# A change to a kernel

A Trainium2 kernel in Tile. Each change is traced through the code before it is run; then its result is given, and at the end why.

## The inputs

From the reference program:

~~~python
D_MODEL = 1024
BATCH = 1
SEQ = 256
DEPTH = 1
D_MIX = D_MODEL
MLSTM_HEADS = 4
MLSTM_DQK = D_MODEL // 16
MLSTM_DV = D_MODEL // 8
GDN_HEADS = 4
GDN_DK = D_MODEL // 8
GDN_DV = D_MODEL // 8
CONV_K = 4
CHUNK = 64
GATE_SOFTCAP = 15.0
ML_QK = MLSTM_HEADS * MLSTM_DQK
ML_V = MLSTM_HEADS * MLSTM_DV
GD_QK = GDN_HEADS * GDN_DK
GD_V = GDN_HEADS * GDN_DV
SPLIT_SIZES = (ML_QK, ML_QK, ML_V, ML_V, MLSTM_HEADS, MLSTM_HEADS,
               GD_QK, GD_QK, GD_V, GD_V, GDN_HEADS, GDN_HEADS)
SPLIT_OFFSETS = tuple(int(o) for o in np.cumsum(SPLIT_SIZES)[:-1])
D_IN_PROJ = int(sum(SPLIT_SIZES))
N_MEM = 256
XA_HEADS = 4
XA_DH = D_MODEL // XA_HEADS
N_EXPERTS = 32
TOP_K = 4
D_EXPERT = D_MODEL
SWIGLU_LIMIT = 7.0
SWIGLU_ALPHA = 1.702
MOE_BLOCK = 256
DEEPNORM_ALPHA = (2.0 * DEPTH) ** 0.25
DEEPNORM_BETA = (8.0 * DEPTH) ** -0.25
LN_EPS = 1e-5
NORM_EPS = 1e-6
kernel_name = 'hybrid_mlstm_gdn_memxattn_moe_deepnorm'
~~~

The reference program's inputs, by name, type and shape:

~~~text
x: float32 [1, 256, 1024]
mem: float32 [1, 256, 1024]
w_in: float32 [1, 1024, 3600]
mlstm_b_i: float32 [1, 4]
mlstm_b_f: float32 [1, 4]
mlstm_norm_w: float32 [1, 512]
gdn_conv_w: float32 [1, 4, 1536]
gdn_a_log: float32 [1, 4]
gdn_dt_bias: float32 [1, 4]
gdn_norm_w: float32 [1, 128]
w_out: float32 [1, 1024, 1024]
ln1_g: float32 [1, 1024]
ln1_b: float32 [1, 1024]
xa_wq: float32 [1, 1024, 1024]
xa_wk: float32 [1, 1024, 1024]
xa_wv: float32 [1, 1024, 1024]
xa_wo: float32 [1, 1024, 1024]
ln2_g: float32 [1, 1024]
ln2_b: float32 [1, 1024]
router_w: float32 [1, 1024, 32]
router_b: float32 [1, 32]
exp_w_gu: float32 [1, 32, 1024, 2048]
exp_b_gu: float32 [1, 32, 2048]
exp_w_down: float32 [1, 32, 1024, 1024]
exp_b_down: float32 [1, 32, 1024]
ln3_g: float32 [1, 1024]
ln3_b: float32 [1, 1024]
~~~

## The kernel

This version passes the check below. Parts that the changes do not touch are left out, as marked.

~~~python
import math
from contextlib import ExitStack
import concourse.bass as bass
import concourse.tile as tile
from concourse import mybir
from concourse.masks import make_identity
from concourse._compat import with_exitstack
F32 = mybir.dt.float32
F32R = mybir.dt.float32r
BF16 = mybir.dt.bfloat16
I32 = mybir.dt.int32
U32 = mybir.dt.uint32
# ... lines 13 to 15 left out
P = 128
D = 1024
KT = 8
T = 256
NH = 4
NE = 32
SLOTS = 64
ALPHA = 2.0 ** 0.25
LN_EPS = 1e-5
NORM_EPS = 1e-6
BIG = 1.0e30
OFF = 10000.0
# ... lines 28 to 34 stand in the diff
OVERFLOW_AT = 11
SLOTS2 = ("mth", "mtl", "kTh", "kTl", "vmh", "vml")
class Lanes:
    def __init__(self):
        self.now, self.lanes = 0.0, []
    def add(self, gen, delay=0.0):
        self.lanes.append([self.now + delay, gen])
    def run(self, main):
        blocked = None
        while True:
            lane = next((l for l in self.lanes if l[0] <= self.now), None)
            if lane is not None:
                self.step(lane)
            elif blocked is None or blocked():
# ... lines 49 to 66 left out
    def drain(self):
        while self.lanes:
            lane = min(self.lanes, key=lambda l: l[0])
# ... lines 70 to 84 left out
def kernel_body(
    ctx: ExitStack,
    tc: tile.TileContext,
    x, x_t, mem_t, w_in, small, mlstm_norm_w, gdn_norm_w, w_out, ln1_g, ln1_b, xa_wq, xa_wk, xa_wv, xa_wo, ln2_g, ln2_b, ln2_c,
# ... lines 89 to 92 left out
    slots=SLOTS,
):
# ... lines 95 to 97 left out
    cst = ctx.enter_context(tc.tile_pool(name="cst", bufs=1, side="left"))
    psp = ctx.enter_context(tc.tile_pool(name="psp", bufs=1, space=bass.MemoryType.PSUM))
    def psum(name):
        return psp.tile([P, 512], F32, tag="tr", name=name, bufs=2)
# ... lines 102 to 104 left out
    ident = cst.tile([P, P], F32, tag="ident", name="ident")
    make_identity(nc, ident)
    rings = [ctx.enter_context(tc.tile_pool(name="ring0", bufs=RINGS[0], side="left"))]
    taken2 = []
    def chunk(name, r=0):
        if r == 2:
            taken2.append(name)
            return at([P, 2048], SLOTS2[(len(taken2) - 1) % 6], name=name)
        return rings[r].tile([P, 2048], F32, tag=f"w{r}", name=name)
    com = ctx.enter_context(tc.tile_pool(name="com", bufs=1, side="left"))
# ... lines 115 to 118 left out
    def ct(shape, tag, dtype=F32, name=None, bufs=None):
        return com.tile(shape, dtype, tag=tag, name=name or tag, bufs=bufs)
    def wt(shape, tag, dtype=F32, name=None, bufs=None):
        return cw.tile(shape, dtype, tag=tag, name=name or tag, bufs=bufs)
    def ft(shape, tag, dtype=F32, name=None, bufs=None):
        return mix.tile(shape, dtype, tag=tag, name=name or tag, bufs=bufs)
    pin = tc.keep_in_program_order
    lanes = Lanes()
    x2d = ct([P, 2, D], "x")
# ... lines 128 to 138 stand in the diff
    nc.scalar.activation(junk0, junk0, AF.Tanh)
    pin(nc.scalar.dma_start(sml, small))
    gst = sml[:, 0:128].rearrange("p (k g c) -> p k g c", k=KT, g=4)
    convw = sml[:, 128:176].rearrange("p (j b) -> p j b", j=4)
    bcol = sml[:, 176:177]
    acol = sml[:, 177:178]
    mixed2 = wt([P, 2, D], "mixed")
# ... lines 146 to 165 stand in the diff
            if self.then is not None:
                self.then()
        def split(self, i):
            if self.parts[i] is not None:
                return
            n, w = (4, 256) if self.rows is None else (2, 512)
            both = wt([P, 2, n, w], "whl", F32R, bufs=3)
            hi, lo = both[:, 0], both[:, 1]
            src = self.tv[:, i * n:i * n + n]
            nc.scalar.activation(hi, src, AF.Copy)
            (nc.gpsimd if self.name in pool_split and i == 1 else nc.vector).tensor_sub(lo, src, hi)
            self.parts[i] = (hi, lo)
            done.add((self.name, i))
    pool_split = ("gk1", "mk0", "mq0", "gq0", "wk0", "wk1")
    def products(pieces):
        blocks, cuts = [], []
        for p in pieces:
            if p["blk"] not in blocks:
                blocks.append(p["blk"])
            if (p["blk"], p["part"]) not in cuts:
                cuts.append((p["blk"], p["part"]))
        loaded, cut, banks = [0], [0], {}
        def ahead(i):
# ... lines 189 to 192 left out
            while cut[0] < len(cuts) and cut[0] <= i + (2 if i else 1):
                blk, part = cuts[cut[0]]
                blk.split(part)
                cut[0] += 1
        for p in pieces:
            blk, i, fresh = p["blk"], cuts.index((p["blk"], p["part"])), False
            if p["ready"] is not None and not p["ready"]():
                ahead(i - 1)
                yield p["ready"]
            ahead(i)
            if p["key"] not in banks:
                banks[p["key"]], fresh = p["bank"]("pp_" + blk.name), True
            ps = banks[p["key"]]
            xh, xl = p["xs"]()
# ... lines 207 to 214 stand in the diff
                kx = k - p["kx"]
                if c is None:
                    o = ps[:, j * T:j * T + T]
                    a = (wh[:, k_, js], wl[:, k_, js], xh[:, kx, :], xl[:, kx, :])
                else:
                    o = ps
                    a = (xh[:, kx, js], xl[:, kx, js], wh[:, k_, :], wl[:, k_, :])
                nc.tensor.matmul(o, a[0], a[2], start=fresh, stop=False, skip_group_check=True)
                fresh = False
                nc.tensor.matmul(o, a[0], a[3], start=False, stop=False, skip_group_check=True)
# ... lines 225 to 234 stand in the diff
        return psp.tile([P, 512], F32, tag="pp", name=name, bufs=2)
    def sv(name):
        return psp.tile([P, 512], F32, tag="sv", name=name, bufs=4)
    def transpose_split(src, c, xs, bank=psum, qs=(0, 1), later=0.0):
        for q in qs:
            ps = bank("ps_tr")
            pv = ps.rearrange("p (k t) -> p k t", k=4)
            for i in range(4):
                k = q * 4 + i
                nc.tensor.transpose(pv[:, i, :], src[:, k * P:k * P + P], ident)
            nc.scalar.activation(xs[0][:, q * 4:q * 4 + 4, c * P:c * P + P], pv, AF.Copy)
# ... lines 246 to 248 left out
    def xs_pair(tag="xt"):
        return (ct([P, KT, T], tag + "h", F32R), ct([P, KT, T], tag + "l", F32R))
    def rsqrt(o, a, t):
        nc.vector.tensor_scalar(t.bitcast(I32), a.bitcast(I32), 1, None, ALU.logical_shift_right)
        nc.vector.tensor_scalar(o.bitcast(I32), t.bitcast(I32), -1.0, RSQRT_MAGIC, ALU.mult, ALU.add)
        for _ in range(3):
# ... lines 255 to 264 left out
    def bc2(m):
        return m.unsqueeze(1).to_broadcast([P, 2, P])
    def bc4(m):
        return m.unsqueeze(1).to_broadcast([P, NH, P])
    done = set()
    def wait(*flags):
        while not all(f in done for f in flags):
            yield 0.0, 0.4
    ti = ft([P, P], "r_f", I32, "ti")
# ... lines 274 to 312 left out
    nc.gpsimd.tensor_scalar(convw, convw, 0.5, None, ALU.mult)
    warm = sv("ps_warm")
    for _ in range(WARM):
        nc.tensor.matmul(warm[:, 0:P], ident, ident, start=True, stop=True)
    for q in range(4):
        qs = slice(2 * q, 2 * q + 2)
        pin(nc.scalar.activation(xs[0][:, qs, :], xt_in[:, qs, :], AF.Copy))
        pin(nc.vector.tensor_sub(xs[1][:, qs, :], xt_in[:, qs, :], xs[0][:, qs, :]))
# ... lines 321 to 329 stand in the diff
        pin(nc.scalar.activation(sgn[32:64], acol[32:64], AF.Exp))
        nc.vector.tensor_scalar(sgn[32:64], sgn[32:64], -1.0, None, ALU.mult)
        ps_g = psum("ps_g")
        for k in range(KT):
            for i, (a, b) in enumerate(((gph, xs[0]), (gph, xs[1]), (gpl, xs[0]))):
                nc.tensor.matmul(ps_g[:, 0:T], a[:, k].rearrange("p g c -> p (g c)"), b[:, k, :], start=(k == 0 and i == 0),
# ... lines 336 to 341 stand in the diff
        r_w = ft([64, T], "r_w")
        r_i = ft([32, T], "r_i")
        cum = ft([64, T], "cum")
# ... lines 345 to 351 stand in the diff
        yield 0.0, 1.5
        nc.scalar.activation(r_e, r_t, AF.Exp)
        nc.vector.tensor_scalar(r_w, r_e, 1.0, None, ALU.add)
        nc.scalar.activation(r_t, r_w, AF.Ln)
        nc.vector.scalar_tensor_tensor(r_e, r_w, -1.0, r_e, ALU.add, ALU.subtract)
        yield 0.0, 2.0
        nc.vector.tensor_tensor(r_t, r_t, r_e, ALU.subtract)
        nc.vector.scalar_tensor_tensor(r_t, r_f, 0.0, r_t, ALU.max, ALU.add)
        nc.vector.tensor_scalar(r_t, r_t, sgn, None, ALU.mult)
        for c in range(2):
            cs = slice(c * P, c * P + P)
            nc.vector.tensor_tensor_scan(cum[:, cs], ones_r, r_t[:, cs], 0.0, ALU.mult, ALU.add)
        nc.vector.tensor_copy(RD[32:64], cum[32:64])
        nc.vector.tensor_scalar(RC[32:64], cum[32:64, 0:P], cum[32:64, P - 1:P], -1.0, ALU.subtract, ALU.mult)
        nc.vector.scalar_tensor_tensor(RA[0:32], r_i, 15.0, cum[0:32], ALU.mult, ALU.subtract)
        nc.vector.tensor_tensor_scan(RD[0:32, 0:P], ones_r[0:32], RA[0:32, 0:P], 0.0, ALU.mult, ALU.max)
        cmi = ft([32, 1], "cmi")
        nc.vector.tensor_tensor(cmi, RD[0:32, P - 1:P], cum[0:32, P - 1:P], ALU.add)
# ... lines 370 to 376 stand in the diff
            nc.tensor.transpose(ps_c[:, c * 160:c * 160 + 64], RA[:, cs], ident[0:64, 0:64])
            nc.tensor.transpose(ps_c[:, c * 160 + 64:c * 160 + 128], RD[:, cs], ident[0:64, 0:64])
            nc.tensor.transpose(ps_c[:, c * 160 + 128:c * 160 + 160], RB[:, cs], ident[0:32, 0:32])
        nc.tensor.transpose(ps_c[:, 320:384], RC, ident[0:64, 0:64])
        nc.vector.tensor_copy(gc, ps_c[:, 0:384])
        nc.scalar.activation(kend, gc[:, 352:356], AF.Exp)
        for c in range(2):
            nc.scalar.activation(em[c], m_c[c], AF.Exp, scale=-1.0)
        nc.scalar.activation(eg1, gcum_c[1], AF.Exp)
        yield 0.7, 1.2
        done.add("gates")
# ... lines 388 to 402 left out
    def conv_silu(ps, blk, o):
        y = ft([P, T], "cv_y", bufs=2)
        s = ft([P, T], "cv_s", bufs=2)
        nc.scalar.activation(y, ps, AF.Copy, scale=convw[:, 3, blk:blk + 1])
        for sh in range(1, 4):
            nc.vector.scalar_tensor_tensor(y[:, sh:T], ps[:, 0:T - sh], convw[:, 3 - sh, blk:blk + 1], y[:, sh:T],
# ... lines 409 to 411 left out
    def post_k(hp):
        def lane(ps):
# ... lines 414 to 417 left out
            done.add(f"k{hp}")
            yield from wait("rk")
            pt = psum("ps_t")
            for j in range(2):
                nc.tensor.transpose(pt[:, j * P:j * P + P], kT[hp * 2 + j][:, 0:P], ident)
            yield 0.43, 0.2
            for j in range(2):
                h = hp * 2 + j
                nc.scalar.activation(k0[:, h, :], pt[:, j * P:j * P + P], AF.Copy, scale=kend[:, h:h + 1])
            done.add(f"kt{hp}")
        return lane
    def post_v(hp):
        def lane(ps):
# ... lines 431 to 437 left out
            yield from wait("rk")
            pt = psum("ps_t")
            ptv = pt.rearrange("p (j c f) -> p j c f", j=2, c=2)
            for j in range(2):
                for c in range(2):
                    nc.tensor.transpose(ptv[:, j, c, :], ys[j][:, c * P:c * P + P], ident)
            yield 0.86, 0.2
            for j in range(2):
                h = hp * 2 + j
                for c in range(2):
                    nc.scalar.activation(bv[c][:, h, :], ptv[:, j, c, :], AF.Copy, scale=rk[:, c, h:h + 1])
            yield 0.0, 0.8
            done.add(f"v{hp}")
        return lane
    def post_q(hp):
        def lane(ps):
            if not ps_q2:
                ps_q2.append(psum("ps_q2"))
            for j in range(2):
                h = hp * 2 + j
                conv_silu(ps[:, j * T:j * T + T], h, qT[h])
                sq = ft([P, T], "r_f", name="sq")
# ... lines 460 to 463 left out
            done.add(f"q{hp}")
            if hp == 1:
                q2 = ft([P, T], "r_f", name="q2")
                nc.vector.tensor_copy(q2, ps_q2[0][:, 0:T])
                yield 0.0, 0.6
                pt = psum("ps_t")
                for c in range(2):
                    nc.tensor.transpose(pt[:, c * P:c * P + P], q2[:, c * P:c * P + P], ident)
# ... lines 472 to 477 left out
    def gdn_prepare():
        yield from wait("gates")
        du_l, dl_l, pk_l = [], [], []
        for c in range(2):
            cs = slice(c * P, c * P + P)
            pg = sv("ps_gb")
            for h in range(NH):
                nc.tensor.matmul(pg[:, h * P:h * P + P], ident[0:64, 32 + h:33 + h].to_broadcast([64, P]), RD[:, cs],
# ... lines 486 to 489 left out
            for h in range(NH):
                gh = gcum_c[c][:, h:h + 1]
                nc.vector.scalar_tensor_tensor(dl[:, h, :], pg[:, h * P:h * P + P], gh, low_neg, ALU.subtract, ALU.subtract)
            nc.scalar.activation(dl, dl, AF.Exp, scale=-1.0)
            yield 0.0, 0.8
            for h in range(NH):
                gh = gcum_c[c][:, h:h + 1]
                nc.vector.scalar_tensor_tensor(du[:, h, :], pg[:, h * P:h * P + P], gh, up_neg, ALU.subtract, ALU.add)
# ... lines 498 to 503 left out
        yield from wait("k0", "k1")
        for c in range(2):
            cs = slice(c * P, c * P + P)
# ... lines 507 to 512 left out
            for h in range(NH):
                nc.vector.scalar_tensor_tensor(jk, pk[:, h * P:h * P + P], 1.0, ident, ALU.mult, ALU.mult,
# ... lines 515 to 525 left out
        for c in range(2):
            n4 = dl_l[c].rearrange("p (r a) s -> p r a s", a=2)
            pt = psum("ps_nt")
            for pr in range(2):
                nc.tensor.transpose(pt[:, pr * P:pr * P + P], n4[:, pr, 1, :], ident)
# ... lines 531 to 540 left out
        done.add("rk")
        yield from wait("q0", "q1")
        for h in range(NH):
            nc.gpsimd.tensor_tensor(qe[:, h, :], qe[:, h, :], qT[h][:, P:T], ALU.mult)
        for c in range(2):
            cs = slice(c * P, c * P + P)
# ... lines 547 to 552 left out
        done.add("qd")
    XY = [(ft([P, 2, 2, P], f"X{c}"), ft([P, 2, 2, P], f"Y{c}")) for c in range(2)]
    def solve_start():
        for c in range(2):
            for t in XY[c]:
                yield 0.0, 2.4
                nc.gpsimd.tensor_copy(t.rearrange("p a r s -> p (a r) s"), bc4(ident))
    def solve(c):
        nn = Nm[c]
        X, Y = XY[c]
        def diag(t, lv, pr=None):
            b = 2 ** lv
            n = P // (2 * b)
            v = t[:, 0, 0, :] if pr is None else t[:, 0, pr, :]
            part = list(v.ap[0])
            return bass.AP(tensor=v.tensor, offset=v.offset,
                           ap=[part, [2 * b, n if pr is not None else 2 * n], [2 * P + b, 2], [1, b]])
# ... lines 570 to 583 left out
        for lv in range(1, 7):
# ... lines 585 to 597 left out
            js = slice(64, P) if lv == 6 else slice(0, P)
# ... lines 599 to 604 left out
            for i, t in enumerate((X, Y)):
                if lv < 6:
                    nc.vector.tensor_tensor(diag(t, lv), diag(t, lv), packed(pu[:, i * T:i * T + T], lv), ALU.subtract)
                else:
                    nc.vector.tensor_tensor(t[:, 1, :, js], t[:, 1, :, js], pv[:, i, :, js], ALU.subtract)
            yield 0.86 if lv < 6 else 0.43, 0.2
        yield 0.0, 0.5
        done.add(f"um{c}")
# ... lines 613 to 618 left out
    def head_out(c, po_h, dn, gate, col0, hs, flags):
        k = len(hs)
# ... lines 621 to 624 left out
        for i in range(k):
            nc.scalar.activation(jk, po_h(i), AF.Square, scale=dn[:, i:i + 1], accum_out=ss[:, i:i + 1])
# ... lines 627 to 631 left out
        yield from wait(*flags)
        for i, h in enumerate(hs):
# ... lines 634 to 636 left out
    def gdn_states():
        yield from wait("um0", "v0", "v1", "kt0", "kt1")
# ... lines 639 to 645 left out
        nc.scalar.activation(vn0, v4(pv), AF.Copy)
# ... lines 647 to 650 left out
        nc.scalar.activation(s1, v4(pss), AF.Copy)
        yield 0.86, 0.6
        pp = sv("ps_p1")
        for h in range(NH):
            nc.tensor.matmul(pp[:, h * P:h * P + P], kT[h][:, P:T], s1[:, h, :], start=True, stop=True)
        yield 0.86, 0.1
        yield from wait("um1", "qd")
        for h in range(NH):
            nc.vector.scalar_tensor_tensor(rr[:, h, :], pp[:, h * P:h * P + P], nbeg[:, h:h + 1], bv[1][:, h, :],
# ... lines 660 to 667 left out
        nc.scalar.activation(vn1, v4(pv1), AF.Copy)
# ... lines 669 to 673 left out
        done.add("gdn_banks")
        yield 1.7, 0.1
        for c, po in enumerate((po0, po1)):
            yield from head_out(c, lambda i: po[:, i * P:i * P + P], rq[:, c, :], zg[c], 512, range(NH), (f"z{c}",))
            done.add(("gdn", c))
    def post_z(c):
        def lane(ps):
# ... lines 681 to 683 left out
            for h in range(2):
                hs = slice(h * 256, h * 256 + 256)
                t = ft([P, T], "cv_s", name="zt", bufs=2)
                nc.scalar.activation(t, ps[:, hs], AF.Tanh, scale=0.5)
                nc.vector.scalar_tensor_tensor(zg[c][:, hs], t, 1.0, zg[c][:, hs], ALU.add, ALU.mult)
            yield 0.0, 1.0
            done.add(f"z{c}")
# ... lines 691 to 693 left out
    mv = [ft([P, NH, P + 1], f"mv{c}") for c in range(2)]
    og = [ft([P, 512], f"og{c}") for c in range(2)]
    for c in range(2):
        nc.gpsimd.memset(mv[c][:, :, P:P + 1], 1.0)
    def post_mt(dst, sc, flag):
        def lane(ps):
            nc.scalar.activation(dst.rearrange("p j t -> p (j t)"), ps, AF.Copy, scale=sc)
            yield 0.0, 0.6
            done.add(flag)
        return lane
    def post_mv(c):
        def lane(ps):
            nc.scalar.activation(mv[c][:, :, 0:P], v4(ps), AF.Copy)
            yield 0.0, 0.6
            done.add(f"mv{c}")
        return lane
    def post_mo(c):
        def lane(ps):
            if c == 0:
                nc.gpsimd.tensor_scalar(mnw, mnw, 0.5, None, ALU.mult)
            nc.scalar.activation(og[c], ps, AF.Tanh, scale=0.5)
            nc.vector.scalar_tensor_tensor(og[c], og[c], 1.0, mnw, ALU.add, ALU.mult)
            yield 0.0, 1.0
            done.add(f"mo{c}")
        return lane
    def mlstm_pair(hp):
        yield from wait("gates", "mq", "mk", "mv0", "mv1", *((("ml0", 0), ("ml0", 1)) if hp else ()))
        sds = []
        pcm = sv("ps_cm")
        for j in range(2):
            h = hp * 2 + j
            nc.tensor.matmul(pcm[:, j * T:j * T + T], ident[0:64, h:h + 1].to_broadcast([64, P]), RD, start=True, stop=True)
# ... lines 726 to 728 left out
            nc.vector.scalar_tensor_tensor(sd[:, 0, :], cm[:, 0:P], u_c[0][:, h:h + 1], up_neg, ALU.subtract, ALU.subtract)
            nc.vector.tensor_scalar(sd[:, 1, :], cm[:, P:T], uB0_c[:, h:h + 1], None, ALU.subtract)
            nc.vector.scalar_tensor_tensor(sd[:, 2, :], cm[:, P:T], u_c[1][:, h:h + 1], up_neg, ALU.subtract, ALU.subtract)
            nc.scalar.activation(sd, sd, AF.Exp, scale=-1.0)
            sds.append(sd)
        psts = [sv("ps_st"), sv("ps_st")]
        for s0 in range(2):
            for j, pst in enumerate(psts):
                rows = slice(j * 64, j * 64 + 64)
                nc.tensor.matmul(pst[:, s0 * T:s0 * P + T], mkT[rows, hp, s0 * P:s0 * P + P], mqT[rows, hp, s0 * P:T],
# ... lines 739 to 745 left out
        for j in range(2):
            h = hp * 2 + j
            nc.tensor.matmul(pov[0][:, j, :], sds[j][:, 0, :], mv[0][:, h, :], start=True, stop=True)
            nc.tensor.matmul(pov[1][:, j, :], sds[j][:, 1, :], mv[0][:, h, :], start=True, stop=False)
            nc.tensor.matmul(pov[1][:, j, :], sds[j][:, 2, :], mv[1][:, h, :], start=False, stop=True)
        yield 1.3, 0.2
        for c in range(2):
# ... lines 753 to 759 left out
            yield from head_out(c, lambda i: pov[c][:, i, 0:P], dn, og[c], 0, (hp * 2, hp * 2 + 1), (f"mo{c}",))
            done.add((f"ml{hp}", c))
    ms = []
    def mixed_transposed(q, flags):
        for c in range(2):
            yield from wait(*[(f, c) for f in flags])
            if not ms:
                ms.append(rings[0].tile([P, KT, T], F32R, tag="w0", name="msh"))
                ms.append(msl)
            yield from transpose_split(mixed[c], c, ms, qs=(q,))
        yield 0.0, 0.6
        done.add(("mixed", q))
# ... lines 772 to 780 left out
    def piece(blk, part, key, k0, xs_, c=None, kx=0, after=None, ready=None, bank=pp, fine=False):
        jobs.append(dict(blk=blk, part=part, key=key, k0=k0, xs=xs_, c=c, kx=kx, after=after, ready=ready, bank=bank, fine=fine))
    def job(src, c0, name, xs_, post, ready=None, then=None, bank=pp):
        blk = Block(src, c0, name, then)
        for i in range(2):
            piece(blk, i, blk, 4 * i, xs_, after=post if i else None, ready=None if i else ready, bank=bank)
    def wide(blk, xs_, c, part, after=None, **kw):
        last = blk.rows == 1 and part == 1
        piece(blk, part, (id(blk.src), blk.c0, c), blk.rows * 4 + part * 2, xs_, c, after=after if last else None, **kw)
    def wide_job(src, c0, name, xs_, post, then=None, bank=pp):
# ... lines 791 to 797 stand in the diff
        nc.sync.dma_start(mnw, mlstm_norm_w.to_broadcast([P, 512]))
        nc.sync.dma_start(gnw, gdn_norm_w.to_broadcast([P, P]))
        nc.sync.dma_start(x2d, x[0].rearrange("(c p) f -> p c f", p=P))
        for src, tag in ((ln1_g, "lng"), (ln1_b, "lnb")):
            norm_1.append(ct([P, D], tag))
            nc.sync.dma_start(norm_1[-1], src.to_broadcast([P, D]))
    of_x = {}
    for j in range(2):
        of_x[f"gk{j}"] = C_GK + j * 256, post_k(j)
        of_x[f"gv{j}"] = C_GV + j * 256, post_v(j)
        of_x[f"gq{j}"] = C_GQ + j * 256, post_q(j)
    of_x["gz"] = C_GZ, post_z
    of_x["mv"] = C_MLV, post_mv
    of_x["mo"] = C_MLO, post_mo
    of_x["mk0"] = C_MLK, post_mt(mkT, 1.0, "mk")
    of_x["mq0"] = C_MLQ, post_mt(mqT, 0.125, "mq")
    for i, n in enumerate(ORDER.split()):
        c0, post = of_x[n]
        (job if len(n) == 3 else wide_job)(
            w_in, c0, n, lambda: xs, post,
            then=loads_between if n == "gq0" else None)
    def post_res(jp, st, c):
        def lane(ps):
            for j in (2 * jp, 2 * jp + 1):
                js = slice(j * 256, j * 256 + 256)
# ... lines 823 to 825 left out
                done.add(("res", id(st), j, c))
            yield 0.0, 1.4
        return lane
    def layer_norm(c, st, gb, flag):
        yield from wait(*[("res", id(st), j, c) for j in range(4)])
        mv_ = ct([P, 2], "ln_mv", bufs=2)
        va = ct([P, 1], "ln_va", bufs=2)
        rs = ct([P, 1], "ln_rs", bufs=2)
        rt = ct([P, 1], "ln_rt", bufs=2)
        nc.vector.bn_aggr(mv_, st[:, c].rearrange("p a b -> p (a b)"))
        nc.vector.tensor_scalar(va, mv_[:, 1:2], LN_EPS, None, ALU.add)
# ... lines 837 to 840 left out
        for q in range(2):
            qs = slice(q * 512, q * 512 + 512)
            nc.vector.scalar_tensor_tensor(o[:, qs], o[:, qs], mv_[:, 0:1], g[:, qs], ALU.subtract, ALU.mult)
            nc.vector.scalar_tensor_tensor(o[:, qs], o[:, qs], rs, b[:, qs], ALU.mult, ALU.add)
            yield 0.0, (3.0, 6.0)[q]
        done.add((flag, c))
    st1 = ct([P, 2, 4, 6], "ln_st")
    wouts = [[Block(w_out, jp * 512, f"wout{hf}{jp}", rows=hf) for jp in range(2)] for hf in range(2)]
    for hf in range(2):
        for jp in range(2):
            flag = ("mixed", 1) if hf else "gdn_banks" if jp else ("mixed", 0)
            for part in range(2):
                for c in range(2):
                    wide(wouts[hf][jp], lambda: ms, c, part, post_res(jp, st1, c), ready=(lambda f: lambda: f in done)(flag),
                         bank=sv if jp else pp)
# ... lines 856 to 859 left out
    rings.append(ctx.enter_context(tc.tile_pool(name="ring1", bufs=RINGS[1], side="right", reuse_waits="tile")))
    rings.append(None)
    att = ctx.enter_context(tc.tile_pool(name="att", bufs=1, side="right", reuse_waits="tile"))
    def at(shape, tag, dtype=F32, name=None, bufs=None):
        return att.tile(shape, dtype, tag=tag, name=name or tag, bufs=bufs)
    loads = [("gu", 0, k) for k in range(KT - 2)]
    for e in range(1, n_experts):
        loads += [("gu", e, k) for k in range(KT)]
# ... lines 868 to 874 left out
    def prefetch(n):
        while n_loaded[0] < min(n, len(loads)):
            kind, e, i = loads[n_loaded[0]]
            t = chunk(f"{kind}{e}_{i}", slot_of[n_loaded[0] % len(slot_of)])
# ... lines 879 to 882 left out
            elif e < n_experts - 1:
                nc.sync.dma_start(t.rearrange("p (k f) -> p k f", k=2),
                                  exp_w_down[0, e, i * 256:i * 256 + 256, :].rearrange("(k p) f -> p k f", p=P))
            else:
                tv = t.rearrange("p (k f) -> p k f", k=KT)
                src = exp_w_down[0, e].rearrange("(k p) f -> p k f", p=P)[:, :, i * 256:i * 256 + 256]
                for ks in (slice(0, 4), slice(4, 8)) if i == 3 else (slice(0, KT),):
                    nc.sync.dma_start(tv[:, ks], src[:, ks])
    jobs = []
    kTm = [at([P, KT, T], t, F32R) for t in ("kTh", "kTl")]
    mem_sb = chunk("mem").rearrange("p (k t) -> p k t", k=KT)
    nc.sync.dma_start(mem_sb, mem_t.rearrange("(k p) t -> p k t", p=P))
    mts = (at([P, KT, T], "mth", F32R), at([P, KT, T], "mtl", F32R))
    vm = [at([P, 2, D], t, F32R) for t in ("vmh", "vml")]
# ... lines 897 to 899 left out
    for q in range(2):
        qs = slice(q * 4, q * 4 + 4)
        nc.scalar.activation(mts[0][:, qs, :], mem_sb[:, qs, :], AF.Copy)
        nc.vector.tensor_sub(mts[1][:, qs, :], mem_sb[:, qs, :], mts[0][:, qs, :])
    def x1_transposed():
        for c in range(2):
            yield from wait(("x1", c))
            tap("x1", x_sb[c], slice(c * P, c * P + P))
            if c == 0:
                xs1.extend(xs_pair())
            yield from transpose_split(x_sb[c], c, xs1, later=0.8)
        yield 0.0, 0.6
        done.add("x1t")
    def in_parts(parts, ps):
        nc.scalar.activation(parts[0], ps, AF.Copy)
        nc.vector.tensor_sub(parts[1], ps, parts[0])
# ... lines 916 to 918 left out
    def post_km(j):
        def lane(ps):
            in_parts([a[:, 2 * j:2 * j + 2, :].rearrange("p j t -> p (j t)") for a in kTm], ps)
            yield 0.0, 0.6
            done.add(f"km{j}")
        return lane
    def post_vm(jp):
        def post(c):
            def lane(ps):
                in_parts([a[:, c, jp * 512:jp * 512 + 512] for a in vm], ps)
                yield 0.0, 0.6
                done.update((f"vm{2 * jp}{c}", f"vm{2 * jp + 1}{c}"))
            return lane
        return post
    def post_qm(h):
        def lane(ps):
            done.add(f"q{h}")
# ... lines 936 to 943 left out
            done.add(f"s{h}")
# ... lines 945 to 950 left out
            for c in range(2):
                nc.scalar.activation(pr[:, c, :], ps_s[:, c * T:c * T + T], AF.Exp, bias=mx[:, c:c + 1], scale=1.0 / 16.0,
# ... lines 953 to 958 left out
            pt = psum("ps_t")
            ptv = pt.rearrange("p (m t) -> p m t", m=2)
            for c in range(2):
                for m in range(2):
                    nc.tensor.transpose(ptv[:, m, c * P:c * P + P], pr[:, c, m * P:m * P + P], ident)
            yield 0.86, 0.2
            pT = [at([P, 2, T], "pT", F32R, bufs=2) for _ in range(2)]
            in_parts(pT, ptv)
            yield 0.0, 1.4
            yield from wait(f"vm{h}0", f"vm{h}1")
# ... lines 969 to 975 left out
            if not oth:
                for t in ("mixed", "otl"):
                    both = wt([P, 2, 4, T], t, F32R, "oth")
                    oth.append((both[:, 0], both[:, 1]))
            hi, lo = (a[:, h % 2 * 2:h % 2 * 2 + 2, :] for a in oth[h // 2])
            nc.scalar.activation(hi, pov, AF.Copy)
            nc.vector.tensor_sub(lo, pov, hi)
            yield 0.0, 1.2
            done.add(f"o{h}")
        return lane
    for j in range(4):
        job(xa_wk, j * 256, f"wk{j}", lambda: mts, post_km(j), bank=sv)
    for jp in range(2):
        wide_job(xa_wv, jp * 512, f"wv{jp}", lambda: mts, post_vm(jp), bank=sv)
# ... lines 990 to 998 left out
        for part in range(2):
# ... lines 1000 to 1004 left out
        for jp, part in ((0, 1), (1, 0), (1, 1)):
            piece_xo(1, jp, c, part)
    def slots_free():
        yield from wait("x1t", *[f"vm{h}{c}" for h in range(NH) for c in range(2)])
        prefetch(RINGS[1] + EARLY + 2)
        yield from wait("q3")
# ... lines 1011 to 1013 left out
        yield from wait("s0", "s1", "s2", "s3")
        prefetch(RINGS[1] + EARLY + 4)
        for n, flags in ((5, (("wxo01", 0), ("wxo01", 1))), (7, ("o0", "o1", "o2", "o3")),
                         (8, (("wxo10", 0), ("wxo10", 1))), (9, (("wxo11", 0), ("wxo11", 1)))):
            yield from wait(*flags)
# ... lines 1019 to 1033 left out
    before = at([P, P], "before")
    ones1 = at([P, 1], "ones1")
    nc.gpsimd.memset(before, 1.0)
    nc.gpsimd.memset(ones1, 1.0)
    nc.gpsimd.affine_select(before, before, pattern=[[1, P]], compare_op=ALU.is_gt, fill=0.0, base=0, channel_multiplier=-1)
# ... lines 1039 to 1046 left out
    eps = at([P, 1], "eps")
    pl, px0, n_l = [], [], [0, 0]
    def router_start():
        nc.gpsimd.memset(eps, LN_EPS)
        gb = at([P, 2, T], "pr", name="gb", bufs=2)
        part = at([P, 2, NE], "lgs", name="part")
# ... lines 1053 to 1062 left out
    def logits(c, j):
        yield from wait(("res", id(st2), j, c))
# ... lines 1065 to 1078 left out
    def norm2(c):
        o, hs = x_sb[c], [slice(h * 512, h * 512 + 512) for h in range(2)]
        yield from wait(("res", id(st2), 3, c))
# ... lines 1082 to 1105 left out
        if c == 0:
            yield from wait("norm2")
# ... lines 1108 to 1114 left out
        if c == 1:
            yield from wait(("rank", 0))
# ... lines 1117 to 1154 left out
    rings.append(ctx.enter_context(tc.tile_pool(name="ring3", bufs=RINGS[3], side="left", reuse_waits="tile")))
# ... lines 1156 to 1216 left out
    acc = []
    def gates_transposed():
        pgt = psum("ps_gt")
        for c in range(2):
            nc.tensor.transpose(pgt[0:64, c * P:c * P + P], G[:, c].rearrange("p a e -> p (a e)"), ident)
# ... lines 1222 to 1224 left out
    def acc_start():
        acc.extend([sv(f"acc{c}{h}") for h in range(2)] for c in range(2))
        for c in range(2):
            for h in range(2):
                pin(nc.tensor.matmul(acc[c][h], GT[h * 32:h * 32 + 32, c * P:c * P + P], bdn[h * 32:h * 32 + 32, :],
                                     start=True, stop=False, skip_group_check=True))
    def acc_residual():
        for c in range(2):
            for h in range(2):
                nc.tensor.matmul(acc[c][h], idal, x_sb[c][:, h * 512:h * 512 + 512], start=False, stop=False,
                                 skip_group_check=True)
    def gather(p):
# ... lines 1237 to 1240 left out
        banks = [psum("ps_x0"), psum("ps_x1")]
# ... lines 1242 to 1245 left out
    def scatter_weights(rk, gh, gp):
# ... lines 1247 to 1250 left out
        ps = psum("ps_gp")
        for c in range(2):
            nc.tensor.transpose(ps[:, c * P:c * P + P], og_[:, c].rearrange("p a s -> p (a s)"), ident)
# ... lines 1254 to 1257 left out
    def gate_up(sel, xe, w, fills={}, in_order=False):
        pgu = [psp.tile([P, 512], F32, tag="pp", name=n, bufs=2) for n in ("ps_glu", "ps_lin")]
        bs = at([P, 2, T], "pT", F32R, "bs", bufs=2)[:, 0]
        nc.scalar.activation(bs.rearrange("p (q s) -> p q s", q=4), sel.unsqueeze(2).to_broadcast([P, 4, 64]), AF.Copy)
        for k in range(KT):
            wk = w(k)
            for i in range(2):
                for h in range(2):
                    c0 = i * 1024 + h * 512
                    first = nc.tensor.matmul(pgu[i][h * 64:h * 64 + 64, :], xe[:, k, :], wk[:, c0:c0 + 512],
                                             start=(k == 0), stop=False, skip_group_check=True)
                    if in_order and k == 0:
                        pin(first)
            if k in fills:
                fills[k]()
        for i in range(2):
            for n, bias in enumerate((bgh, bgl)):
                nc.tensor.matmul(pgu[i], bs[:, i * P:i * P + P], bias, start=False, stop=(n == 1), skip_group_check=True)
        if not act:
            ay = ct([P, 2, D], "xtl", name="ay")
            act.extend((ct([P, 4, 512], "xth", name="glu"), ay[:, 0].rearrange("p (j c s) -> p j c s", j=2, c=4),
# ... lines 1279 to 1281 left out
        nc.scalar.activation(th, gl, AF.Tanh, scale=0.851)
# ... lines 1283 to 1285 left out
    def act_transposed(b):
        ps = psum("ps_at")
        pv = ps.rearrange("p (c s) -> p c s", c=4)
        for c in range(4):
            nc.tensor.transpose(pv[:, c, :], act[0][:, 2, c * P:c * P + P], ident)
        nc.scalar.activation(act[1][:, b], pv, AF.Copy)
    def scatter_pair(gps):
        for c in range(2):
            for h in range(2):
                nc.tensor.matmul(acc[c][h], gps[h][:, c * P:c * P + P], act[2][:, h, :], start=False, stop=False,
                                 skip_group_check=True)
    def rows_of(b, h):
        return slice((h ^ b) * 64, (h ^ b) * 64 + 64)
    def down_rows(b, w, y=None, final=False):
        py = psum("ps_y")
        for kt in range(KT):
            f, c = kt // 4, kt % 4
            wk = w(kt // 2) if kt % 2 == 0 else wk
            for h in range(2):
# ... lines 1305 to 1307 left out
                nc.tensor.matmul(o.rearrange("p (i c) -> p i c", i=4) if final else o, act[1][:, b, c, f * 64:f * 64 + 64], wh,
                                 start=(kt == 0), stop=(kt == KT - 1), skip_group_check=True)
        if y is None:
            nc.vector.tensor_copy(act[2][rows_of(b, 0), 0, :], py[rows_of(b, 0), :])
            nc.scalar.activation(act[2][rows_of(b, 1), 1, :], py[rows_of(b, 1), :], AF.Copy)
# ... lines 1313 to 1316 left out
    def gate_up_of(e, **kw):
        gate_up(ident[:, 4 * e:4 * e + 4], xe_t[e // 2 % 2][:, :, e % 2 * 64:e % 2 * 64 + 64], w_of("gu", e), **kw)
    def norm_row(i, h):
        ps = psum("ps_gb")
        nc.tensor.matmul(ps, ident[0:8, 2 * i + h:2 * i + h + 1].to_broadcast([8, P]), act[0][0:8, 3], start=True, stop=True)
        return ps
    def rows_of_norm3(i):
        for h in range(2):
            nc.scalar.activation(gb3[:, i, h * 512:h * 512 + 512], norm_row(i, h), AF.Copy)
# ... lines 1326 to 1333 left out
    def overflow(p):
        spare = [chunk(f"ov_w{i}", slot_of[(n_loaded[0] + i) % len(slot_of)]) for i in range(2)]
        for t in spare:
            nc.sync.dma_start(t[0:1, :], gu_src(0, 0)[0:1, :])
        def w_chunk(src, i):
            t = spare[i % 2]
            nc.gpsimd.dma_start(t if len(src.shape) == 2 else t.rearrange("p (k f) -> p k f", k=2), src)
            return t
        cnt_v = nc.values_load(cnt_i, min_val=0, max_val=T)
        with tc.If(cnt_v > SLOTS):
            with tc.For_i(0, n_experts) as e:
# ... lines 1345 to 1350 left out
                nc.vector.tensor_copy(bs0, ident[:, bass.ds(e * 4, 4)])
                for rnd in range(1, T // SLOTS):
# ... lines 1353 to 1355 left out
                    ps = psum("ps_x")
                    for c in range(2):
                        nc.vector.tensor_scalar(ohr[:, c], iom, rk_[:, c:c + 1], None, ALU.is_equal)
                        gather_tile(ps, c, ohr, 0, KT)
                    xe2 = xe_t[p % 2][:, :, 0:64]
                    nc.scalar.activation(xe2, ps.rearrange("p (k s) -> p k s", k=KT), AF.Copy)
# ... lines 1362 to 1370 left out
                    for c in range(2):
                        for h in range(2):
                            nc.tensor.matmul(acc[c][h], gp2[h * 64:h * 64 + 64, c * P:c * P + P], y2[h * 64:h * 64 + 64, :],
# ... lines 1374 to 1381 left out
    for p in range(n_pairs):
# ... lines 1383 to 1388 left out
        if p == 0:
            for i, src in enumerate((ln3_g, ln3_b, ln2_g, ln2_b)):
                nc.sync.dma_start(act[0][2 * i:2 * i + 2, 3, :], src[0].rearrange("(h f) -> h f", h=2))
# ... lines 1392 to 1400 left out
        if not final:
            if p == 1:
                norm2_end(0)
                gate_up_of(b, fills={1: lambda: norm2_end(1), 6: acc_residual})
            elif p:
                gate_up_of(b)
            gather(p + 1)
            weights_half(p, 0)
            down_rows(0, w_of("dn", a))
            weights_half(p, 1)
            act_transposed(1)
            if p == OVERFLOW_AT:
                overflow(p)
        else:
            gb3 = rings[0].tile([P, 2, D], F32, tag="w0", name="gb3")
            fills = {}
            for i in range(2):
                fills[2 + i] = lambda i=i: weights_half(p, i)
                fills[4 + i] = lambda i=i: rows_of_norm3(i)
            gate_up_of(b, fills=fills)
    def down_columns(i):
        cs = slice(i * P, i * P + P)
        w = weights["dn", last, i].rearrange("p (k h f) -> p k h f", k=KT, h=2)
        rows = [rows_of(1, h) for h in range(2)]
        py = [psum("ps_y"), pp("ps_y")]
        for kt in range(KT):
            f, c = kt // 4, kt % 4
            for h in range(2):
                nc.tensor.matmul(py[h][rows[h], 0:P], act[1][:, 1, c, f * 64:f * 64 + 64], w[:, kt, h, :],
                                 start=(kt == 0), stop=(kt == KT - 1), skip_group_check=True)
        nc.vector.tensor_copy(act[2][rows[0], 0, cs], py[0][rows[0], 0:P])
        nc.scalar.activation(act[2][rows[1], 1, cs], py[1][rows[1], 0:P], AF.Copy)
    def scatter_columns(i):
        for h in range(2):
            c0 = i % 2 * 256 + h * P
            for c in range(2):
                nc.tensor.matmul(acc[c][i // 2][:, c0:c0 + P], gps[h][:, c * P:c * P + P], act[2][:, h, i * P:i * P + P],
                                 start=False, stop=(i % 2 == 1 and h == 1), skip_group_check=True)
    def stats_columns(i):
        for c in range(2):
            nc.vector.bn_stats(st3[:, c, i, :], acc[c][i // 2][:, i % 2 * 256:i % 2 * 256 + 256])
    down_rows(0, w_of("dn", last - 1), final=True)
    act_transposed(1)
    st3 = act[0][:, 0, 0:48].rearrange("p (c n s) -> p c n s", c=2, n=4)
    mv3 = mt([P, 2, 2], "mv3")
# ... lines 1446 to 1483 stand in the diff
_OUTS = [((1, 256, 1024), 'float32')]
def _layouts(inputs):
    import numpy as _np
    a = {n: _np.asarray(v) for n, v in inputs.items()}
    w = a["w_in"][0]
    a["x_t"] = a["x"][0].T
    a["mem_t"] = a["mem"][0].T
    gates = [w[:, c:c + NH] for c in (C_IF + NH, C_BA + NH, C_IF, C_BA)]
    g = _np.stack(gates, axis=1).reshape(KT, P, NH * NH).transpose(1, 0, 2).reshape(P, -1)
# ... lines 1493 to 1496 left out
    a["ln2_c"] = _np.stack([a["ln2_g"][0], a["ln2_b"][0]]).reshape(2, KT, P).transpose(2, 0, 1)
    a["small"] = _np.concatenate([g, conv, cols], axis=1)
    return {n: _np.ascontiguousarray(a[n]) for n in _INS}
def kernel(**inputs):
# ... lines 1501 to 1503 left out
    from concourse import mybir as _mybir
    from concourse.bass_utils import run_bass_kernel_spmd as _run
    nc = _bacc.Bacc("TRN2", target_bir_lowering=False, num_devices=1)
    arrays, args = {}, []
    for name, a in _layouts(inputs).items():
        arrays[f"in_{name}_dram"] = a
        args.append(nc.dram_tensor(f"in_{name}_dram", a.shape, _mybir.dt.from_np(a.dtype), kind="ExternalInput").ap())
    for i, (shape, dtype) in enumerate(_OUTS):
        dt = _mybir.dt.from_np(_np.dtype(dtype))
        args.append(nc.dram_tensor(f"out_{i}_dram", shape, dt, kind="ExternalOutput").ap())
# ... lines 1514 to 1518 left out
~~~

## The check

Each version is built for the chip and then run in the instruction-level simulator with its race detector on. The run must end, and the outputs must be finite and agree with the reference within bounds. A version can fail by a data race, a semaphore race, a deadlock, NaN or inf, wrong values, a read of memory that it has not written, or a refusal by the build. The simulator fills memory that was never written with NaN and refuses most reads of bytes that still belong to an earlier tile. Tile gives a tile its slot at its first write; tiles of one tag take their slots in the order in which the code first writes them, while other ready work may be reordered; a deadlock over slots is found when the kernel is built. The race detector takes semaphore waits and drains, with what follows from them, as order. Queue order serves between TensorE's matmuls and transposes, except in the row-tile case below; on another engine it does not order a compute instruction's write after an earlier compute instruction's read, whatever the distance. It also counts as data races, when nothing orders them, two engines on one PSUM bank and 32-partition quadrant, reads included; two matmuls from different row tiles of one tiling mode into one bank and quadrant; and two Pool instructions in which different Q7 cores both read or both write the same 16 partitions, the cores being counted from each operand's start partition. A wait on an engine's compute instruction covers its earlier compute instructions. Most reads of SBUF or PSUM bytes last written under another tensor's name are refused, padding included.

## Change 1, to the kernel above

~~~diff
--- before.py
+++ after.py
@@ -28,7 +28,7 @@
 RSQRT_MAGIC = 1597463007.0
 C_MLQ, C_MLK, C_MLV, C_MLO = 0, 256, 512, 1024
 C_IF, C_GQ, C_GK, C_GV, C_GZ, C_BA = 1536, 1544, 2056, 2568, 3080, 3592
-ORDER = "gk0 mv gk1 mk0 mq0 gq0 gv0 mo gv1 gq1 gz"
+ORDER = "mv gk0 gk1 mk0 mq0 gq0 gv0 mo gv1 gq1 gz"
 RINGS = (6, 3, 6, 5)
 WARM = 10
 EARLY = 3
@@ -128,11 +128,12 @@
     x_sb = [x2d[:, c, :] for c in range(2)]
     xs = (ct([P, KT, T], "xth", F32R), ct([P, KT, T], "xtl", F32R))
     xt_in = chunk("xt_in").rearrange("p (k t) -> p k t", k=KT)
-    gk0_in = chunk("gk0_in").rearrange("p (k c) -> p k c", k=KT)
+    mv0_in = chunk("mv0_in").rearrange("p (k c) -> p k c", k=4)
     for q in range(4):
         qs, rows = slice(2 * q, 2 * q + 2), slice(q * 256, q * 256 + 256)
         nc.sync.dma_start(xt_in[:, qs, :], x_t[rows, :].rearrange("(k p) t -> p k t", p=P))
-        nc.sync.dma_start(gk0_in[:, qs, :], w_in[0, rows, C_GK:C_GK + 256].rearrange("(k p) c -> p k c", p=P))
+        if q < 2:
+            nc.sync.dma_start(mv0_in[:, qs, :], w_in[0, rows, C_MLV:C_MLV + 512].rearrange("(k p) c -> p k c", p=P))
     sml = ft([P, 178], "sml")
     junk0 = ft([P, 1], "junk0")
     nc.vector.memset(junk0, 0.0)
@@ -146,20 +147,22 @@
     msl = wt([P, KT, T], "otl", F32R, "msl")
     gphl = wt([P, 2, KT, 4, 32], "whl", F32R, "gphl", bufs=3)
     gph, gpl = gphl[:, 0], gphl[:, 1]
-    gk0_parts = [wt([P, 2, 4, 256], "whl", F32R, "gk0hl", bufs=3) for _ in range(2)]
+    mv0_parts = [wt([P, 2, 2, 512], "whl", F32R, "mv0hl", bufs=3) for _ in range(2)]
     nc.gpsimd.memset(gph.bitcast(F32), 0.0)
     nc.gpsimd.memset(gpl.bitcast(F32), 0.0)
     class Block:
         def __init__(self, src, c0, name, then=None, rows=None):
             self.src, self.c0, self.name, self.then, self.rows = src, c0, name, then, rows
-            self.parts = [(t[:, 0], t[:, 1]) for t in gk0_parts] if name == "gk0" else [None, None]
+            self.parts = [(t[:, 0], t[:, 1]) for t in mv0_parts] if name == "mv0" else [None, None]
         def load(self):
-            if self.name == "gk0":
+            if self.name == "mv0":
                 return
             if self.rows is not None:
                 self.tv = chunk(self.name).rearrange("p (k c) -> p k c", k=4)
-                nc.sync.dma_start(self.tv, self.src[0, self.rows * 512:self.rows * 512 + 512, self.c0:self.c0 + 512]
-                                  .rearrange("(k p) c -> p k c", p=P))
+                for ks in (slice(0, 2), slice(2, 4)) if self.name == "mv1" else (slice(0, 4),):
+                    r0 = self.rows * 512
+                    nc.sync.dma_start(self.tv[:, ks], self.src[0, r0 + ks.start * P:r0 + ks.stop * P, self.c0:self.c0 + 512]
+                                      .rearrange("(k p) c -> p k c", p=P))
             else:
                 self.tv = chunk(self.name).rearrange("p (k c) -> p k c", k=KT)
                 nc.sync.dma_start(self.tv, self.src[0, :, self.c0:self.c0 + 256].rearrange("(k p) c -> p k c", p=P))
@@ -207,8 +210,6 @@
             wh, wl = blk.parts[p["part"]]
             c = p["c"]
             steps = [(j, k_) for j in ((0, 1) if c is None else (c,)) for k_ in range(4 if c is None else 2)]
-            if blk.name == "gk0":
-                steps.sort(key=lambda v: v[1])
             for n, (j, k_) in enumerate(steps):
                 js = slice(j * P, j * P + P)
                 k = p["k0"] + k_
@@ -225,10 +226,11 @@
                 nc.tensor.matmul(o, a[1], a[2], start=False, stop=(k == KT - 1), skip_group_check=True)
                 if p["fine"]:
                     yield 0.65
-                elif blk.name == "gk0":
-                    yield 0.35
+                elif blk.name == "mv0":
+                    yield 0.65
                 elif n == 3 or len(steps) == n + 1:
                     yield 1.28
+            done.add(("product", blk.name, p["part"]))
             if p["after"] is not None:
                 lanes.add(p["after"](ps), 0.3)
     def pp(name):
@@ -321,9 +323,10 @@
         if q == 0:
             pin(nc.scalar.activation(gph[:, :, :, 0:4], gst, AF.Copy))
             pin(nc.vector.tensor_sub(gpl[:, :, :, 0:4], gst, gph[:, :, :, 0:4]))
-        hi, lo = (gk0_parts[q // 2][:, i, q % 2 * 2:q % 2 * 2 + 2] for i in range(2))
-        pin(nc.scalar.activation(hi, gk0_in[:, qs, :], AF.Copy))
-        pin(nc.vector.tensor_sub(lo, gk0_in[:, qs, :], hi))
+        if q < 2:
+            hi, lo = (mv0_parts[q][:, i] for i in range(2))
+            pin(nc.scalar.activation(hi, mv0_in[:, qs, :], AF.Copy))
+            pin(nc.vector.tensor_sub(lo, mv0_in[:, qs, :], hi))
     def gates():
         pin(nc.vector.tensor_scalar(b15, bcol, 1.0 / 15.0, None, ALU.mult))
         nc.vector.memset(sgn[0:32], -1.0)
@@ -336,6 +339,7 @@
                                  stop=(k == KT - 1 and i == 2))
             if k % 2:
                 yield 0.7, (1.4 if k < KT - 1 else 0.3)
+        yield from wait(("mv1", 1))
         r_f = ft([64, T], "r_f")
         r_t = ft([64, T], "r_t")
         r_e = ft([64, T], "r_e")
@@ -345,7 +349,7 @@
         nc.scalar.activation(r_f[0:32], ps_g[0:32, 0:T], AF.Tanh, bias=b15[0:32], scale=1.0 / 15.0)
         nc.scalar.activation(r_i, ps_g[64:96, 0:T], AF.Tanh, bias=b15[64:96], scale=1.0 / 15.0)
         nc.scalar.activation(RA[32:64], ps_g[96:128, 0:T], AF.Tanh, scale=0.5)
-        nc.vector.tensor_scalar(r_f[32:64], ps_g[32:64, 0:T], bcol[32:64], None, ALU.add)
+        pin(nc.vector.tensor_scalar(r_f[32:64], ps_g[32:64, 0:T], bcol[32:64], None, ALU.add))
         nc.vector.tensor_scalar(r_f[0:32], r_f[0:32], -15.0, None, ALU.mult)
         nc.vector.tensor_scalar(RA[32:64], RA[32:64], 0.5, 0.5, ALU.mult, ALU.add)
         nc.vector.scalar_tensor_tensor(r_t, r_f, -1.0, r_f, ALU.mult, ALU.min)
@@ -370,7 +374,7 @@
         nc.vector.tensor_tensor_scan(RD[0:32, P:T], ones_r[0:32], RA[0:32, P:T], cmi, ALU.mult, ALU.max)
         nc.vector.tensor_tensor(RB, RD[0:32], cum[0:32], ALU.add)
         nc.vector.tensor_scalar(RC[0:32], RA[0:32, 0:P], cum[0:32, P - 1:P], None, ALU.add)
-        yield 0.0, 4.5
+        yield from wait(("product", "gk1", 0))
         ps_c = psum("ps_c")
         for c in range(2):
             cs = slice(c * P, c * P + P)
@@ -791,7 +795,7 @@
         for r in range(2):
             blk = Block(src, c0, f"{name}{r}", then if r else None, rows=r)
             order = [(c, i) for c in range(2) for i in range(2)]
-            for c, part in order if bank is pp and r == 0 else [(c, i) for i, c in order]:
+            for c, part in order if bank is pp and r == 0 and name != "mv" else [(c, i) for i, c in order]:
                 wide(blk, xs_, c, part, post(c), bank=bank)
     norm_1 = []
     def loads_between():
@@ -1446,38 +1450,48 @@
     va3, rs3, rt3, nm3, nr3, sd3 = (mt([P, 2, 1], n) for n in ("va3", "rs3", "rt3", "nm3", "nr3", "sd3"))
     nc.ordered = {"gpsimd", "tensor", "vector", "scalar"}
     nc.scalar.activation(junk, eps, AF.Sqrt)
+    o3 = ct([P, 2, D], "xth", name="o3")
+    hs = [slice(h * 512, h * 512 + 512) for h in range(2)]
+    def scaled(c):
+        nc.vector.tensor_tensor(o3[:, c, hs[0]], acc[c][0], gb3[:, 0, hs[0]], ALU.mult)
     down_columns(0)
     for i in range(1, 4):
         down_columns(i)
         scatter_columns(i - 1)
         stats_columns(i - 1)
+        if i > 1:
+            scaled(i - 2)
     scatter_columns(3)
+    shift = [pp("ps_sh"), psum("ps_sh")]
+    for c in range(2):
+        nc.tensor.matmul(shift[c], ones1[0:1].to_broadcast([1, P]), gb3[0:1, 1, hs[0]], start=True, stop=False)
     stats_columns(3)
     for c in range(2):
         nc.vector.bn_aggr(mv3[:, c, :], st3[:, c].rearrange("p a b -> p (a b)"))
+    nc.vector.tensor_scalar(va3, mv3[:, :, 1:2], LN_EPS, None, ALU.add)
+    nc.scalar.activation(sd3, mv3[:, :, 1:2], AF.Sqrt, bias=eps)
     nc.vector.tensor_scalar(nm3, mv3[:, :, 0:1], -1.0, None, ALU.mult)
-    nc.vector.tensor_scalar(va3, mv3[:, :, 1:2], LN_EPS, None, ALU.add)
-    o3 = ct([P, 2, D], "xth", name="o3")
-    hs = [slice(h * 512, h * 512 + 512) for h in range(2)]
-    def store(c, h):
-        (nc.sync, nc.scalar)[h].dma_start(out[0, c * P:c * P + P, hs[h]], o3[:, c, hs[h]])
-    nc.scalar.activation(sd3, mv3[:, :, 1:2], AF.Sqrt, bias=eps)
-    for h in range(2):
-        nc.scalar.activation(o3[:, 0, hs[h]], acc[0][h], AF.Identity, bias=nm3[:, 0])
-        nc.gpsimd.tensor_tensor(o3[:, 0, hs[h]], o3[:, 0, hs[h]], gb3[:, 0, hs[h]], ALU.mult)
-    nc.vector.scalar_tensor_tensor(o3[:, 1, hs[0]], acc[1][0], mv3[:, 1, 0:1], gb3[:, 0, hs[0]], ALU.subtract, ALU.mult)
+    def centred(c):
+        nc.vector.scalar_tensor_tensor(o3[:, c, hs[1]], acc[c][1], mv3[:, c, 0:1], gb3[:, 0, hs[1]], ALU.subtract, ALU.mult)
+    def finish(c, h):
+        nc.vector.scalar_tensor_tensor(o3[:, c, hs[h]], o3[:, c, hs[h]], rs3[:, c], gb3[:, 1, hs[1]] if h else shift[c],
+                                       ALU.mult, ALU.add)
+        (nc.sync, nc.scalar)[c].dma_start(out[0, c * P:c * P + P, hs[h]], o3[:, c, hs[h]])
+    centred(0)
     rsqrt_from(rs3, va3, sd3, rt3)
     nc.vector.tensor_tensor(nr3, nm3, rs3, ALU.mult)
-    nc.scalar.activation(o3[:, 1, hs[1]], acc[1][1], AF.Identity, bias=nr3[:, 1], scale=rs3[:, 1])
-    nc.vector.scalar_tensor_tensor(o3[:, 1, hs[0]], o3[:, 1, hs[0]], rs3[:, 1], gb3[:, 1, hs[0]], ALU.mult, ALU.add)
-    store(1, 0)
-    nc.vector.scalar_tensor_tensor(o3[:, 0, hs[0]], o3[:, 0, hs[0]], rs3[:, 0], gb3[:, 1, hs[0]], ALU.mult, ALU.add)
-    store(0, 0)
-    nc.vector.tensor_tensor(o3[:, 1, hs[1]], o3[:, 1, hs[1]], gb3[:, 0, hs[1]], ALU.mult)
-    nc.gpsimd.tensor_tensor(o3[:, 1, hs[1]], o3[:, 1, hs[1]], gb3[:, 1, hs[1]], ALU.add)
-    nc.vector.scalar_tensor_tensor(o3[:, 0, hs[1]], o3[:, 0, hs[1]], rs3[:, 0], gb3[:, 1, hs[1]], ALU.mult, ALU.add)
-    store(0, 1)
-    store(1, 1)
+    pn = psum("ps_nr")
+    nr_row = act[0][0:1, 0, 64:64 + T]
+    for c in range(2):
+        nc.tensor.transpose(pn[0:1, c * P:c * P + P], nr3[:, c, :], ident)
+    nc.scalar.activation(nr_row, pn[0:1, 0:T], AF.Copy)
+    for c in range(2):
+        nc.tensor.matmul(shift[c], nr_row[:, c * P:c * P + P], gb3[0:1, 0, hs[0]], start=False, stop=True)
+    finish(0, 1)
+    centred(1)
+    finish(1, 1)
+    finish(0, 0)
+    finish(1, 0)
 _INS = ['x', 'x_t', 'mem_t', 'w_in', 'small', 'mlstm_norm_w', 'gdn_norm_w', 'w_out', 'ln1_g', 'ln1_b', 'xa_wq',
         'xa_wk', 'xa_wv', 'xa_wo', 'ln2_g', 'ln2_b', 'ln2_c', 'router_w', 'router_b', 'exp_w_gu', 'exp_b_gu', 'exp_w_down',
         'exp_b_down', 'ln3_g', 'ln3_b']
~~~

### Trace

**1. The diff in order.**
- `ORDER` puts `mv` before `gk0`.
- The preload becomes `mv0_in`, a `w0` ring chunk viewed as k=4 x 512, filled for q=0,1.
- `mv0_parts` replaces `gk0_parts` in tag `whl` (bufs=3). `Block.__init__` and `load` now test for "mv0", and `mv1` loads in two halves.
- `products` drops the gk0 sort, changes the yield, and adds a `("product", name, part)` flag.
- The opening split loop writes `mv0_parts` for q<2.
- `gates` waits on `("mv1", 1)`, pins one Vector instruction, and replaces a delay with a wait on `("product","gk1",0)`.
- `wide_job` uses the part-outer order for `mv` in both halves.
- Tail: `o3` (tag `xth`) is written early by `scaled`. `shift` banks come from `pp` and `tr`, an `nr_row` lives inside `act[0]`, and the final normalisation and stores are rearranged.

**2. mv0 preload shapes.** `mv0_in` is 2048 elements as [P,4,512]. For q=0, rows 0..255 fill k=0,1; for q=1, rows 256..511 fill k=2,3. `mv0_parts[q][:, i]` is [P,2,512], and `mv0_in[:, qs, :]` is the same shape. `piece` takes k0 = rows*4 + part*2, so part 0 covers k 0,1 and part 1 covers k 2,3, with `wh[:, k_, :]`, k_ in 0..1. The `whl` tile stays at 2*2*512*4 = 8 KiB, equal to `gphl` (2*8*4*32*4). Shapes agree.

**3. The mv1 halves.** With r0=512, ks=0..2 reads rows 512..767 and ks=2..4 reads 768..1023. Together they cover `tv`. For other wide blocks `slice(0,4)` gives the old range. Closed.

**4. Accumulation order for mv.** The pairs become (c,part) = (0,0),(1,0),(0,1),(1,1) for r=0 and again for r=1. Keys differ by c, so each c owns its own `pp` bank, and `fresh` is true once per bank. The Trainium skill's PSUM page says `first_mm` clears the whole bank over the written quadrants. Since no second group shares either bank, nothing is lost. `post(c)` is attached only at rows==1, part==1. Closed.

**5. Can `whl` run out of slots?** The tiles in order are `gphl`, mv0 part 0, mv0 part 1. The cuts are mv0p0, mv0p1, mv1p0, mv1p1, gk0p0 and so on. At the third piece i=1, so `ahead` splits mv1p0 and mv1p1. These need two of the three slots that `gphl`, mv0p0 and mv0p1 hold. The last gate matmuls may be written after that split. They need only `gph`, `gpl` and `xs`, all written by the pinned opening loop. No order set that names TensorE shows at this point, since the printed `nc.ordered = {...}` comes much later, so TensorE may take those matmuls while mv1's wait. No cycle shows.

**6. Do the new waits end?** `split` does `done.add((self.name, i))`, and mv1 part 1 passes through it because its parts start as None. `("product","gk1",0)` is added after gk1's first piece. mv, gk0 and gk1 have `ready=None`, so the main stream reaches it without the gates. `post_k` takes `psum("ps_t")` only after "rk", so it holds no `tr` bank while waiting. Both waits end. Lines 189 to 192 and the lane start are left out.

**7. Tail: which tile holds what?** `gate_up` runs `act.extend((ct([P, 4, 512], "xth", name="glu"), ...`, so `act[0]` is tile `glu`, tag `xth`, pool `com`. `com` is built with `bufs=1`, and `ct` passes `bufs=None` here. `xth` therefore has a single 8 KiB slot. `o3 = ct([P, 2, D], "xth", name="o3")` is another 8 KiB tile of the same tag, so it can get its slot only once `glu` is released.

**8. When is `glu` last used?** `st3 = act[0][:, 0, 0:48]...` is a view of `glu`. It is written by `stats_columns(0..3)` and read by both `bn_aggr`. The change adds `nr_row = act[0][0:1, 0, 64:64 + T]`, written by ScalarE and read by the two closing `shift` matmuls. In the old code o3's first write was the `AF.Identity` activation after both `bn_aggr`, when `glu` was finished.

**9. When is `o3` first written now?** Running the loop:
- Before it: `down_columns(0)`.
- i=1: down 1, scatter 0, stats 0, no `scaled`.
- i=2: down 2, scatter 1, stats 1, then `scaled(0)`, a `nc.vector.tensor_tensor(o3[:, 0, hs[0]], ...)`. This is o3's first write.
- i=3: down 3, scatter 2, stats 2, `scaled(1)`.
- After: scatter 3, stats 3, `bn_aggr`, `nr_row`, shift matmuls.

So `glu` still has stats 2, stats 3, two `bn_aggr` and all `nr_row` accesses ahead of it.

**10. Could the scheduler move `scaled(0)` later?** A release depends on all accessors of the tile. If Vector could be reordered, `scaled` could slip behind the shift matmuls, since the `nr_row` chain needs `mv3`, `rs3` and `nm3` but not `o3`. However, `nc.ordered = {"gpsimd", "tensor", "vector", "scalar"}` stands just above this block. Vector must issue `scaled(0)` before `stats_columns(2)`. `scaled(0)` waits for the release of `glu`; that release waits for `stats_columns(2)`, queued behind `scaled(0)` on the same engine. This is a closed cycle on every schedule that keeps the order, with no timing involved.

**11. Remaining tail places.** The `shift` matmuls have K=1 with both operands on partition 0: `ones1[0:1]` broadcast to [1,128] and `gb3[0:1, 1, hs[0]]`. Their `start=True` group stays open in two banks of its own. `pn` takes another `tr` bank after `psum("ps_y")` is free. `finish` with h=0 has one PSUM tensor input, `shift[c]`, and o3 in SBUF, which the PSUM page allows (at most one PSUM input). The algebra holds: x*g*rs + (b + nr*g) with nr = -mean*rs. Values would be right if it ran.

**12. Weighing.** The front half closes on the printed lines. The tail asks for the single `xth` slot while `glu` in that slot is still needed by later instructions on the same ordered engine. The builder is expected to find this slot deadlock before anything runs, so it ranks first. The remaining doubt is how `nc.ordered` is honoured, as its definition is not printed.

Verdict before the run: it deadlocks (chance of passing: 6 in 100).

### Result

The version deadlocked.

~~~text
DeadlockException: Deadlock detected!
Tile o3_7345 (needed by I-7418, InstTensorTensor from kernel.py::83) is waiting for a slot of tag 'xth' of pool 'com' (bufs=1); all of that tag's slots are held by glu_3276.
If the tiles on a line above must be live at the same time, raise bufs= for their tag or give some of them another tag.
  line 1528, in kernel: with _tile.TileContext(nc) as tc:
~~~

## Trying a fix

Steps 7 to 10 found this fault: I-7418 is the InstTensorTensor of `scaled(0)`, o3_7345 the new `o3`, and glu_3276 is `act[0]`, holding `xth` (bufs=1). `o3` needs a slot without later readers; tag `x` offers `x2d`'s equal 8 KiB, on the printed lines last read in `acc_residual`.

~~~diff
--- before.py
+++ after.py
@@ -1451,5 +1451,5 @@
     nc.ordered = {"gpsimd", "tensor", "vector", "scalar"}
     nc.scalar.activation(junk, eps, AF.Sqrt)
-    o3 = ct([P, 2, D], "xth", name="o3")
+    o3 = ct([P, 2, D], "x", name="o3")
     hs = [slice(h * 512, h * 512 + 512) for h in range(2)]
     def scaled(c):
~~~

`x2d` and `o3` have the same shape, so no space is added, and `scaled(0)` no longer waits for `glu`, which may keep `st3` and `nr_row`. The last printed use of `x_sb` is in pair 1, well before the tail. The risk is a left-out tile of tag `x` still live there, or a race or wrong value in the new tail that the build failure hid. Both look unlikely from the printed lines. Chance of passing: 84 in 100.

The patched version passed the check.

The patch cures the fault: `glu` keeps its slot for `st3` and `nr_row`, and `o3` no longer waits for that slot. The run confirms the whole changed version in the simulator; it was not run on a chip. "last read in `acc_residual`" holds for the printed lines only. No part of the change is given up. Moving `st3` and `nr_row` out of `glu` would also break the cycle on the printed lines; it was not tried.

## Why change 1 failed

The deciding rule, that a tile takes its slot at its first write, is stated in the check; a kept order on one engine then closes the cycle.

On a chip. The build stops while the instructions are being ordered, so no program exists and nothing reaches a chip.

The trace in hindsight. The forecast was right, for the right cause; steps 7 to 10 decided it. The message does not mention `nc.ordered`, but a deadlock in place of a postponed `scaled(0)` is what a kept Vector order gives. Recounted: 8 KiB for `glu` and for o3, and 8 KiB for each `whl` tile, agree. One detail of step 5 is false: `gph` and `gpl` are not all written by the pinned opening loop, which fills only `[:, :, :, 0:4]`; the rest comes from the two earlier `nc.gpsimd.memset` lines. Nothing in the forecast rested on it. Step 6 left the lane start to unprinted lines, and step 5's "No cycle shows" rested partly on order not printed; the patched version passes with those lines unchanged. No second fault showed.

To carry over. When a change moves a tile's first write earlier, or adds later accesses to a tile whose slot that write needs, list every later access to the tile that holds the slot, views such as `st3` and `nr_row` included, and check whether a kept engine order or a data dependence puts any of them behind that write.
